# Second-level Winograd for the fourth product in later regions, and a new scheme for measuring A and B

A Trainium2 kernel in Tile, reviewed for correctness before it was run.

## The reference

~~~python
import numpy as np
def setup_inputs():
    m, k, n = 4096, 4096, 4096
    return {
        "a": np.random.randn(m, k).astype(np.float32),
        "b": np.random.randn(k, n).astype(np.float32),
        "alpha": np.float32(0.01),
    }
def reference(a: np.ndarray, b: np.ndarray, alpha: np.float32) -> np.ndarray:
    x = np.matmul(a, b)
    return np.where(x > 0, x, alpha * x)
import numpy as _np_drawn
_drawn = setup_inputs
def setup_inputs():
    _np_drawn.random.seed(242238721)
    return _drawn()
~~~

## The kernel before

This version passed the check below.

Parts that the change does not touch are left out, as marked.

~~~python
from contextlib import ExitStack
import concourse.bass as bass
import concourse.tile as tile
from concourse import mybir
from concourse._compat import with_exitstack
from concourse.masks import make_identity
P = 128
DT = mybir.dt.float16
BF16 = mybir.dt.bfloat16
FP32 = mybir.dt.float32
U32 = mybir.dt.uint32
SQUARE = mybir.ActivationFunctionType.Square
I32 = mybir.dt.int32
ADD = mybir.AluOpType.add
SUB = mybir.AluOpType.subtract
MULT = mybir.AluOpType.mult
MAX = mybir.AluOpType.max
MIN = mybir.AluOpType.min
LE = mybir.AluOpType.is_le
GE = mybir.AluOpType.is_ge
X = mybir.AxisListType.X
XY = mybir.AxisListType.XY
KC = 8
KW = KC * P
KU = 4
RUNS = [2, 1]
NT = 512
MT = 4
RM = MT * P
TURNS = [[0], [0, 1], [1, 2, 3], [2, 3]]
CACHED = 2
EVEN = 4.0
GREATEST = 1e7
LEAST = 1.0
# ... lines 35 to 42 left out
):
    nc = tc.nc
    M, K = a.shape
# ... lines 46 to 48 left out
    G = M // (2 * RM)
    J = N // (2 * NT)
    small_pool = ctx.enter_context(tc.tile_pool(name="small", bufs=1))
    a_pool = ctx.enter_context(tc.tile_pool(name="ablk", bufs=2))
    x_pool = ctx.enter_context(tc.tile_pool(name="x", bufs=3))
    b_pool = ctx.enter_context(tc.tile_pool(name="bblk", bufs=2))
    a16_pool = ctx.enter_context(tc.tile_pool(name="a16", bufs=3))
    c_pool = ctx.enter_context(tc.tile_pool(name="c", bufs=2))
    dram_pool = ctx.enter_context(tc.tile_pool(name="kept", bufs=1, space=bass.MemoryType.DRAM))
    psum_pool = ctx.enter_context(tc.tile_pool(name="psum", bufs=1, space=bass.MemoryType.PSUM))
    ident = small_pool.tile([P, P], DT, name="ident")
    make_identity(nc, ident)
    ctx.enter_context(tc.manual_schedule())
    w = small_pool.tile([P, NT], DT, name="w")
    nc.vector.memset(w, 0.0)
    x = small_pool.tile([P, 8], FP32, name="x")
    nc.vector.memset(x, 0.0)
    b_two = [x_pool.tile([P, KC // 2, 2 * NT], FP32, name="b_in", tag="x") for _ in range(2)]
    b_in = [b_two[c // 4][:, c % 4, :] for c in range(KC)]
    a_in = x_pool.tile([P, MT, KW], FP32, name="a_in", tag="x")
    per = KC // RUNS[0]
    src = b[:per * P, :2 * NT].rearrange("(p c) n -> p c n", p=P)
    half = per * P // 2
    nc.sync.dma_start(a_in[:, 0, :half], a[:P, :half])
    nc.scalar.dma_start(a_in[:, 0, half:2 * half], a[:P, half:2 * half])
    nc.scalar.dma_start(b_in[0][:, :NT], src[:, 0, :NT])
    nc.sync.dma_start(b_in[0][:, NT:], src[:, 0, NT:])
    nc.scalar.activation(x, x, SQUARE)
    wp = psum_pool.tile([P, NT], FP32, name="wp", tag="ps3")
    for _ in range(11):
        nc.tensor.matmul(wp, w[:, :P], w, start=True, stop=True)
    at = {}
    bt = {}
    def new_a(g, h, u):
        if (g, h, u) not in at:
            tag = f"a{h + 1}{u // 2 + 1}"
            at[g, h, u] = a_pool.tile([P, KC // 2, RM, 2], DT, name=tag, tag=tag)
        return at[g, h, u]
    def new_b(j, u, nt):
        if (j, u, nt) not in bt:
            tag = f"b{u // 2 + 1}{nt + 1}"
            bt[j, u, nt] = b_pool.tile([P, KC, NT], DT, name=tag, tag=tag)
        return bt[j, u, nt]
    def load_a(row, k0, kw, tiles, to, dt=DT):
        kc = kw // P
        held = []
        def fetch():
            a16 = a16_pool.tile([P, 4 * tiles, kw // 4], dt, name="a16")
            for q in range(4):
                src = a[row:row + tiles * P, k0 + q * kw // 4:k0 + (q + 1) * kw // 4]
                nc.gpsimd.dma_start(a16[32 * q:32 * q + 32], src.rearrange("(g i) w -> i g w", i=32))
            held.append(a16)
        def turn(t0=0, t1=tiles):
            parts = to(t0, t1)
            n = kc // 2 // len(parts)
            src = (held[0][:, 4 * t0:4 * t1, :].rearrange("p g w -> p (g w)").bitcast(U32)
                   .rearrange("p (g j c) -> p g c j", j=32, c=kc // 2))
            for i, part in enumerate(parts):
                nc.vector.transpose(
                    part.rearrange("p c m e -> p c (m e)").bitcast(U32)
                    .rearrange("p c (g i) -> p g c i", i=32),
                    src[:, :, i * n:(i + 1) * n, :],
                )
        return fetch, turn
    def pieces_a(g, h, u, urgent=False):
        if u >= 2 or g:
            return [whole_half(g, h, mt, u // 2) for mt in range(MT) if u % 2 == 0]
        tiles = 2 * RUNS[u]
        kw = KW // RUNS[u]
        def piece(mt, tiles, r):
            def to(t0, t1):
                rows = slice((mt + t0) * P, (mt + t1) * P)
                return [new_a(g, h, u)[:, r * kw // P // 2:(r + 1) * kw // P // 2, rows, :]]
            row = ((g * 2 + h) * MT + mt) * P
            return load_a(row, u * KW + r * kw, kw, tiles, to)
        pieces = [piece(mt, tiles, r) for mt in range(0, MT, tiles) for r in range(RUNS[u])]
        if urgent:
            pieces[:1] = [piece(mt, 2, 0) for mt in range(0, MT, 2)]
        return pieces
    def whole_half(g, h, mt, half):
        def to(t0, t1):
            rows = slice((mt + t0) * P, (mt + t1) * P)
            return [new_a(g, h, 2 * half + k)[:, :, rows, :] for k in range(2)]
        return load_a(((g * 2 + h) * MT + mt) * P, half * 2 * KW, 2 * KW, 1, to)
    def rows_of(mat, u, c, wide, whole):
        if u >= 2 or whole:
# ... lines 135 to 140 left out
        return mat[k0:k0 + per * P, :].rearrange("(p c) n -> p c n", p=P)[:, c % per:c % per + wide, :]
    def b_rows(j, u, c, wide, nt=None, whole=False):
        n0 = j * 2 * NT + (nt or 0) * NT
        return rows_of(b[:, n0:n0 + (2 * NT if nt is None else NT)], u, c, wide, whole)
    def load_b(j, u, c, wide, nt):
        nc.gpsimd.dma_start(new_b(j, u, nt)[:, c:c + wide, :], b_rows(j, u, c, wide, nt))
    def place(g, h, mt, j, nt):
        row = ((g * 2 + h) * MT + mt) * P
        col = (j * 2 + nt) * NT
        return out[row:row + P, col:col + NT]
    def plain(t):
        return t.rearrange("p c m e -> p (c m e)").rearrange("p (c m) -> p c m", c=KC)
    def a_cols(t, c, mt, is_plain=False):
        rows = slice(mt * P, (mt + 1) * P)
        return plain(t)[:, c, rows] if is_plain else t[:, c // 2, rows, c % 2]
    def new_bank(i):
        return psum_pool.tile([P, NT], FP32, name="ps", tag=f"ps{i}")
    stats = small_pool.tile([P, 3, 2, 16], FP32, name="stats")
    nc.gpsimd.memset(stats[:, 0], 0.0)
    nc.gpsimd.memset(stats[:, 1], 3e38)
    nc.gpsimd.memset(stats[:, 2], 0.0)
    class Measure:
        def __init__(self, which, parts, pairs, room=None):
            self.which, self.parts, self.pairs, self.room = which, parts, pairs, room
            self.held = []
        def place(self, n):
            if self.room is not None:
                return self.room[:, n]
            return a16_pool.tile([P, 2048], BF16, name="sq", tag="a16")
        def square(self, n):
            to = self.place(n)
            nc.scalar.activation(to, self.parts[n], SQUARE)
            self.held.append(to)
        def begin(self):
            for n in range(3):
                self.square(n)
        def end(self):
            total, *more = self.held
            nc.vector.tensor_add(total, total, more[0])
# ... lines 180 to 183 left out
    def fold(which, total, turned, pairs, weight=1.0):
# ... lines 185 to 190 left out
        r = small_pool.tile([P, 16], FP32, name="r")
# ... lines 192 to 201 left out
    class MeasureFirst(Measure):
        def end(self):
            for pairs, n in ((False, 0), (True, 2)):
                if n:
# ... lines 206 to 238 left out
    def leaky(t):
        nc.vector.scalar_tensor_tensor(t, t, alpha, t, op0=MULT, op1=MAX if alpha <= 1 else MIN)
    def spill(t, h, mt, banks):
        for nt in range(2):
            kept = part[h][:, mt, nt * NT:(nt + 1) * NT]
# ... lines 244 to 260 left out
    a_rounded = a_pool.tile([P, MT, KW], DT, name="a_rounded", tag="a22")
# ... lines 262 to 278 left out
    def turn_a(i, r, tiles):
# ... lines 280 to 283 left out
        else:
            tag = "ps7" if r else f"ps{4 + i}"
            turned = psum_pool.tile([P, per, 2 if r else 1, P], DT, name="turned", tag=tag)
# ... lines 287 to 308 left out
    def mm0(mt, c, nt, stop=False):
# ... lines 310 to 315 left out
        mm(banks[mt, nt], 0, 0, mt, nt, c, not started, stop)
    def work(keep=0):
        now = waiting[:len(waiting) - keep]
        del waiting[:len(now)]
        for nt in range(2):
            for mt, c in now:
# ... lines 322 to 347 left out
    room = x_pool.tile([P, 4, KC // 2 * RM], BF16, name="room", tag="x")
    part[0] = x_pool.tile([P, MT, 2 * NT], FP32, name="part", tag="x")
# ... lines 350 to 363 left out
    for i in range(1, len(steps)):
# ... lines 365 to 381 left out
        if first:
            banks = {(mt, nt): new_bank(2 * mt + nt) for mt in range(MT) for nt in range(2)}
            if h not in part:
                part[h] = x_pool.tile([P, MT, 2 * NT], FP32, name="part", tag="x")
# ... lines 386 to 399 left out
    kept = dram_pool.tile([2, KU * KW, NT], DT, name="kept")
    kept_t = {name: dram_pool.tile([2, P, KC * NT], DT, name=f"kept_{name}") for name in ("t3", "t2")}
    regions = [(0, j) for j in range(1, J)]
    regions += [(g, j) for g in range(1, G) for j in ([2, 0, 3, 1] if g == 2 else [2, 0, 1, 3])]
    def fetch_b(i, quads, ks):
        if i >= len(regions):
            return
        for half, nt in quads:
            for k in ks:
                fetch_unit(i, 2 * half + k, nt)
    def move_t(name, t, k, out, queue=nc.sync):
        ends = kept_t[name][k], t.rearrange("p c n -> p (c n)")
        queue.dma_start(*(ends if out else ends[::-1]))
    def fetch_unit(i, u, nt):
        g, j = regions[i]
        half = u // 2
        t = b_pool.tile([P, KC, NT], DT, name="b", tag=f"b{half + 1}{nt + 1}")
# ... lines 417 to 421 left out
        else:
            for c in range(0, KC, 4):
                nc.gpsimd.dma_start(t[:, c:c + 4, :], b_rows(j, u, c, 4, nt, g > 0))
            if j == CACHED:
                wide = KC // (RUNS + [1, 1])[u]
                for c in range(0, KC, wide):
                    nc.sync.dma_start(rows_of(kept[nt], u, c, wide, False), t[:, c:c + wide, :])
    have_b = {(0, u, nt): bt[1, u, nt] for u in range(2) for nt in range(2)}
    s = {}
    whole_s = {}
    first_a = at[0, 0, 0]
    def flat(t):
        if t is first_a:
            return plain(t).rearrange("p (c e) m -> p c m e", e=2)
        return t.rearrange("p c m e -> p (c m e)")
    def like(t, other):
        return t if other is first_a else t.rearrange("p c m e -> p (c m e)")
    def a_sum(to, x0, x1, op):
        if x0 is first_a or x1 is first_a:
            f = lambda t: flat(t) if t is first_a else t
        else:
            f = flat
        nc.vector.tensor_tensor(f(to), f(x0), f(x1), op)
    def new_s(g, name):
        t = whole_s[g, name] = x_pool.tile([P, 2, KC // 2, RM, 2], DT, name=name, tag="x")
# ... lines 447 to 449 left out
    def sum_a(g, name):
        blk = lambda h, half, k: at[g, h, 2 * half + k]
        if name != "s3" and (g, name, 0) not in s:
            new_s(g, name)
        for k in range(2):
            if name == "s1":
                a_sum(s[g, "s1", k], blk(1, 0, k), blk(1, 1, k), ADD)
            elif name == "s2":
                a_sum(s[g, "s2", k], s[g, "s1", k], blk(0, 0, k), SUB)
            elif name == "s3":
                s[g, "s3", k] = blk(1, 0, k)
                a_sum(s[g, "s3", k], blk(0, 0, k), blk(1, 0, k), SUB)
            else:
                a_sum(s[g, "s4", k], blk(0, 1, k), s[g, "s2", k], SUB)
    def operand(g, name, k):
        if name[0] == "s":
            return s[g, name, k]
        return at[g, int(name[1]) - 1, 2 * (int(name[2]) - 1) + k]
    def b_sum(to, x0, x1, op):
        f = lambda t: t.rearrange("p c n -> p (c n)")
        nc.vector.tensor_tensor(f(to), f(x0), f(x1), op)
    def measure(i, which, x, y, room=None):
        if which:
            tiles = [have_b[i, 2 * x + k, y] for k in range(2)]
        else:
            tiles = [at[regions[i][0], x, 2 * y + k] for k in range(2)]
        parts = halves(tiles[0]) + halves(tiles[1])
        if tiles[0] is first_a:
            return MeasureFirst(which, parts, None)
        return Measure(which, parts, not which, room)
    def judge(line):
        ends = small_pool.tile([P, 3, 2], FP32, name="ends")
        for n, op in enumerate((MAX, MIN, ADD)):
            nc.vector.tensor_reduce(ends[:, n], stats[:, n], axis=X, op=op)
        lines = dram_pool.tile([P, 6], FP32, name="lines")
        nc.sync.dma_start(lines, ends.rearrange("p n w -> p (n w)"))
        nc.sync.dma_start(line, lines.rearrange("p k -> (p k)").rearrange("(o k) -> o k", o=1))
        yield
        by = line.rearrange("o (p n w) -> o n w p", n=3, w=2)
        most, least, total, ok, more = (
            small_pool.tile([1, 2], FP32, name=name) for name in ("most", "least", "total", "ok", "more"))
        for t, n, op in ((most, 0, MAX), (least, 1, MIN), (total, 2, ADD)):
            nc.vector.tensor_reduce(t, by[:, n], axis=X, op=op)
        nc.vector.tensor_scalar(more, least, EVEN, None, op0=MULT)
        nc.vector.tensor_tensor(ok, most, more, LE)
        for t, limit, op in ((most, GREATEST, LE), (least, LEAST, GE), (total, 1e30, LE)):
            nc.vector.tensor_scalar(more, t, limit, None, op0=op)
            nc.vector.tensor_tensor(ok, ok, more, MULT)
        good = small_pool.tile([1, 1], I32, name="good")
        nc.vector.tensor_tensor(good, ok[:, :1], ok[:, 1:], MULT)
        yield good
    A11, A12, A22 = (0, 0, 0), (0, 0, 1), (0, 1, 1)
    B11, B12, B21, B22 = ((1, half, nt) for half in range(2) for nt in range(2))
    MEASURED = {
        (0, 1): (None, [A11], B12, B11), (0, 2): (B21, [B22, A22], B12, A12),
        (1, 0): (A12, [B22], None, None), (1, 1): (A22, [A11], None, None),
        (2, 0): (B21, [A12], None, None), (2, 3): (A22, [A11], None, None),
        (3, 0): (A12, [A22], None, None),
        (3, 1): (B21, [B22], None, None), (3, 3): (B21, [B22], None, None),
    }
    EARLY = {(1, 1): B11, (2, 0): B11, (2, 3): B11, (3, 0): B12, (3, 1): B12, (3, 3): A11}
    PRODUCTS = [("a11", 0, 0), ("a12", 1, 0), ("s2", 0, 0), ("s3", 0, 1), ("s1", 0, 0), ("a22", 1, 0), ("s4", 1, 1)]
    HALF = NT // 2
    QUARTER = KC * HALF
    kept_s2 = dram_pool.tile([2, P, KC * RM], DT, name="kept_s2")
    kept_q = {name: dram_pool.tile([4, P, QUARTER], DT, name=f"kept_q{name}") for name in ("a22", "s4")}
    side = 0
    def a_quarter(t):
        return t.rearrange("p (c m e) -> p c m e", m=HALF, e=2)
    def b_quarter(t):
        return t.rearrange("p (c n) -> p c n", n=HALF)
    def quarters_of_b(i, half, nt):
        return {(k, n): have_b[i, 2 * half + k, nt][:, :, n * HALF:(n + 1) * HALF]
                for k in range(2) for n in range(2)}
    def quarters_of_a(g, name):
        return {(h, k): operand(g, name, k)[:, :, h * HALF:(h + 1) * HALF, :] for h in range(2) for k in range(2)}
    def t3_of_b(y):
        nc.vector.tensor_tensor(y[0, 1], y[1, 1], y[0, 1], SUB)
    def sums_of_b(y, to, some=(2, 4, 1)):
        tt = nc.vector.tensor_tensor
        f = lambda n: b_quarter(to[n])
        if 2 in some:
            tt(f(2), y[0, 1], y[0, 0], ADD)
        if 4 in some:
            tt(f(4), y[1, 0], f(2), SUB)
        if 1 in some:
            tt(f(1), y[1, 1], f(2), SUB)
    def sums_of_a(g, name, room):
        x = {key: q.rearrange("p c m e -> p c (m e)") for key, q in quarters_of_a(g, name).items()}
        made = {}
        def make(n, x0, x1, op):
            made[n] = room(n)
            f = lambda t: made[t].rearrange("p (c m) -> p c m", m=2 * HALF) if isinstance(t, int) else x[t]
            nc.vector.tensor_tensor(f(n), f(x0), f(x1), op)
            nc.sync.dma_start(kept_q[name][n - 1], made[n])
        make(1, (1, 0), (1, 1), ADD)
        make(2, 1, (0, 0), SUB)
        make(3, (0, 0), (1, 0), SUB)
        make(4, (0, 1), 2, SUB)
    def load_sums(name, to, which, queue=nc.sync):
        for n in which:
            queue.dma_start(to[n], kept_q[name][n - 1])
    def quarter_product(xq, yq, to, first=False, by_row=False, banks=1):
        order = [(c, m) for c in range(KC) for m in range(2)]
        if by_row:
            order = [(c, m) for m in range(2) for c in range(KC)]
        for c, m in order:
            rows = slice(m * P, (m + 1) * P)
            nc.tensor.matmul(
                to[m], xq[:, c // 2, rows, c % 2], yq[:, c, :],
                start=first and c == 0 and m < banks, stop=c == KC - 1, skip_group_check=True,
            )
    def into(bank):
        return [bank[:, m * HALF:(m + 1) * HALF] for m in range(2)]
    def pair(bank):
        return bank.rearrange("p (m n) -> p m n", m=2)
    def new_a16(_=None):
        return a16_pool.tile([P, QUARTER], DT, name="q16", tag="a16")
    def load_s2(g, k, later=False):
        t = s[g, "s2", k]
        if later:
            nc.vector.memset(t[:, 0, :1, :1], 0.0)
        nc.sync.dma_start(t.rearrange("p c m e -> p (c m e)"), kept_s2[k])
    def keep_s2(g):
        for k in range(2):
            nc.sync.dma_start(kept_s2[k], s[g, "s2", k].rearrange("p c m e -> p (c m e)"))
    def next_a(g, h, half):
        made = [p for k in range(2) for p in pieces_a(g, h, 2 * half + k)]
        return made
    in_quarters = False
    for i, (g, j) in enumerate(regions):
        ks = (1, 0) if in_quarters else (0, 1)
        late_s2 = in_quarters
        final = i == len(regions) - 1
        turning = i + 1 < len(regions) and regions[i + 1][0] != g
        B = lambda half, nt, k: have_b[i, 2 * half + k, nt]
        ybank = 0 if i % 2 == 0 else 4
        zbank = 4 - ybank
        def product(n, banks, first):
            name, half, nt = PRODUCTS[n]
            todo = [(k, c) for k in ks for c in range(KC)]
            order = [(mt, k, c) for k, c in todo for mt in range(MT)]
            if n == 0 and late_s2:
                order = [(mt, k, c) for k in ks for mts in ((0, 1), (2, 3)) for c in range(KC) for mt in mts]
            for mt, k, c in order:
                t = operand(g, name, k)
                nc.tensor.matmul(
                    banks[mt], a_cols(t, c, mt, t is first_a), B(half, nt, k)[:, c, :],
                    start=first and (k, c) == todo[0], stop=(k, c) == todo[-1], skip_group_check=not first,
                )
        def new_c(side):
            pairs = [c_pool.tile([P, 2, NT], FP32, name="c", tag=f"c{side}") for _ in range(2)]
            return pairs, [pairs[mt // 2][:, mt % 2, :] for mt in range(MT)]
        def keep(banks, side):
            pairs, kept = new_c(side)
            for mt in range(MT):
                nc.scalar.copy(kept[mt], banks[mt])
            return pairs, kept
        def sixth_in_quarters(pairs, banks, v, y, tq, sq):
            b = quarters_of_b(i, 1, 0)
            x = quarters_of_a(g, "a22")
            one, other, third, fourth = banks
            t = lambda n: b_quarter(tq[n])
            sx = lambda n: a_quarter(sq[n])
            next_t, next_s = {}, {}
            y7 = quarters_of_b(i, 1, 1)
            def more(r, n, t):
                block = pairs[r][:, :, n * HALF:(n + 1) * HALF]
                nc.vector.tensor_add(block, pair(t), block)
            def following(n, room=None):
                next_s[n] = new_a16() if room is None else room
                load_sums("s4", next_s, (n,), nc.scalar)
            quarter_product(x[0, 0], b[0, 0], into(one), True)
            add(v[:2], y[:2])
            more(0, 0, one)
            add(v[2:], y[2:])
            quarter_product(sx(1), t(1), into(other), True)
            more(1, 1, other)
            following(4)
            next_t[2] = tq[1]
            quarter_product(x[0, 1], b[1, 0], into(fourth), True)
            leave(v, 1, 1)
            quarter_product(sx(2), t(2), into(one))
            following(2)
            more(0, 1, one)
            sums_of_b(y7, next_t, (2,))
            more(0, 0, fourth)
            quarter_product(sx(4), b[1, 1], into(other))
            following(1, sq[4])
            next_t[4] = tq[2]
            sums_of_b(y7, next_t, (4,))
            more(0, 1, other)
            quarter_product(sx(3), b[0, 1], into(one))
            following(3)
            more(1, 0, one)
            more(1, 1, one)
            quarter_product(x[1, 1], t(4), into(third), True)
            more(1, 0, third)
            next_t[1] = tq[4]
            sums_of_b(y7, next_t, (1,))
            return next_t, next_s
        def seventh_in_quarters(y, one, other, tq, sq):
            pairs, kept = new_c(side)
            b = quarters_of_b(i, 1, 1)
            x = quarters_of_a(g, "s4")
            t = lambda n: b_quarter(tq[n])
            sx = lambda n: a_quarter(sq[n])
            block = lambda r, n: pairs[r][:, :, n * HALF:(n + 1) * HALF]
            onto = lambda r, n: [y[2 * r + m][:, n * HALF:(n + 1) * HALF] for m in range(2)]
            quarter_product(x[0, 1], b[1, 0], onto(0, 0))
            quarter_product(x[0, 0], b[0, 0], into(one), True)
            nc.scalar.copy(block(0, 0), pair(one))
            quarter_product(sx(4), b[1, 1], onto(0, 1))
            quarter_product(x[1, 1], t(4), onto(1, 0))
            quarter_product(sx(2), t(2), into(one))
            nc.scalar.copy(block(0, 1), pair(one))
            quarter_product(sx(1), t(1), into(other), True)
            nc.vector.tensor_add(block(0, 1), pair(other), block(0, 1))
            quarter_product(sx(3), b[0, 1], into(one))
# ... lines 669 to 673 left out
            return kept
        def seventh_at_the_end(y, one, other, tq, sq, one_more):
            pairs, kept = new_c(side)
            b = quarters_of_b(i, 1, 1)
            x = quarters_of_a(g, "s4")
            t = lambda n: b_quarter(tq[n])
            sx = lambda n: a_quarter(sq[n])
            block = lambda r, n: pairs[r][:, :, n * HALF:(n + 1) * HALF]
            onto = lambda r, n: [y[2 * r + m][:, n * HALF:(n + 1) * HALF] for m in range(2)]
            ones = [bank[:, :HALF] for bank in (one, one_more)]
            def copies(n):
                for m in range(2):
                    nc.scalar.copy(kept[m][:, n * HALF:(n + 1) * HALF], ones[m])
            quarter_product(x[0, 0], b[0, 0], ones, True, banks=2)
            copies(0)
            quarter_product(sx(4), b[1, 1], onto(0, 1))
            quarter_product(sx(2), t(2), ones)
            copies(1)
            for mt in (2, 3):
                nc.scalar.copy(kept[mt][:, HALF:], y[mt][:, HALF:])
            quarter_product(sx(1), t(1), into(other), True)
            nc.vector.tensor_add(block(0, 1), pair(other), block(0, 1))
            nc.vector.tensor_add(block(1, 1), pair(other), block(1, 1))
            quarter_product(x[0, 1], b[1, 0], onto(0, 0))
            even = nc.values_load(good[0:1, 0:1], min_val=0, max_val=1)
            add(kept[:2], y[:2])
            leave(kept[:2], 0, 1)
            quarter_product(x[1, 1], t(4), onto(1, 0))
            for mt in (2, 3):
                nc.scalar.copy(kept[mt][:, :HALF], y[mt][:, :HALF])
            quarter_product(sx(3), b[0, 1], ones, by_row=True)
            for mt in (2, 3):
                both_halves = kept[mt].rearrange("p (h n) -> p h n", h=2)
                nc.vector.tensor_add(both_halves, ones[mt - 2].unsqueeze(1).to_broadcast([P, 2, HALF]), both_halves)
                leaky(kept[mt])
                last = place(g, 0, mt, j, 1), kept[mt]
                if mt == 2:
                    nc.sync.dma_start(*last)
            return even, last
        def add(acc, banks):
            for to, bank in zip(acc, banks):
                nc.vector.tensor_add(to, bank, to)
        def leave(acc, h, nt):
            for mt, t in enumerate(acc):
                leaky(t)
                nc.sync.dma_start(place(g, h, mt, j, nt), t)
        if i == 0:
            for u, nt in ((2, 0), (2, 1), (3, 0), (3, 1)):
                fetch_unit(0, u, nt)
            for to, kept_part in stores:
                nc.gpsimd.dma_start(to, kept_part)
            sum_a(g, "s1")
            sum_a(g, "s2")
        coming = {}
        if turning:
            for h in range(2):
                for half in range(2):
                    coming[h, half] = next_a(g + 1, h, half)
        def fetch_a(h, half, some=slice(None)):
            if turning:
                for fetch, turn in coming[h, half][some]:
                    fetch()
                    turn()
        y = [new_bank(ybank + mt) for mt in range(MT)]
        z = [new_bank(zbank + mt) for mt in range(MT)]
        middle, late_ones, fifth, sixth = MEASURED.get((g, j), (None, [], None, None))
        middle = middle and measure(i, *middle)
        late_ones = [measure(i, *x) for x in late_ones]
        first_of_group = i == 0 or regions[i - 1][0] != g
        in_quarters = g > 0 and not turning
        early = measure(i, *EARLY[g, j]) if (g, j) in EARLY else None
        if early:
            early.begin()
        if first_of_group and g:
            keep_s2(g)
        product(0, y, True)
        if early:
            early.end()
        if middle:
            middle.begin()
        have_t2 = g > 1 and j == CACHED
        if have_t2:
            for k in ks:
                t = have_b[i, k, 0] = b_pool.tile([P, KC, NT], DT, name="b", tag="b11")
                move_t("t2", t, k, False, nc.scalar)
        _, u1 = keep(y, side)
        for k in ks:
            if have_t2:
                break
            b_sum(B(0, 1, k), B(1, 1, k), B(0, 1, k), SUB)
            if late_s2 and k == ks[0]:
                load_s2(g, ks[1], True)
            b_sum(B(0, 0, k), B(0, 1, k), B(0, 0, k), ADD)
            if g == 1 and j == CACHED:
                move_t("t3", B(0, 1, k), k, True)
                move_t("t2", B(0, 0, k), k, True)
        if middle:
            middle.end()
        if first_of_group:
            sum_a(g, "s3")
            if g:
                sum_a(g, "s4")
        fetch_a(0, 0, slice(3 if g else None))
        product(1, z, True)
        add(u1, z)
        leave(u1, 0, 0)
        if g:
            fetch_a(0, 0, slice(3, None))
        for k in ks:
            b_sum(B(1, 0, k), B(1, 0, k), B(0, 0, k), SUB)
        if first_of_group and g:
            sums_of_a(g, "s4", new_a16)
        if not g:
            fetch_a(0, 1)
        product(2, y, False)
        if late_ones:
            late_ones[0].begin()
        u2_pairs, u2 = keep(y, 1 - side)
        for k in ks:
            b_sum(B(0, 0, k), B(1, 1, k), B(0, 0, k), SUB)
        if g:
            fetch_a(0, 1)
        if i == 0:
            sum_a(g, "s4")
        if late_ones:
            late_ones[0].end()
        if in_quarters:
            t = x_pool.tile([P, 4, QUARTER], DT, name="q", tag="x")
            tq, sq = {2: t[:, 0], 1: t[:, 1], 4: t[:, 2]}, {4: t[:, 3]}
        if in_quarters and first_of_group:
            sums_of_a(g, "a22", lambda n: sq.setdefault(n, sq[4] if n == 4 else new_a16()))
        elif in_quarters:
            for n in (1, 2, 3):
                sq[n] = new_a16()
            load_sums("a22", sq, (1, 2, 3, 4))
        z = [new_bank(zbank + mt) for mt in range(MT)]
        product(3, z, True)
        _, v = keep(z, side)
        fetch_b(i + 1, [(0, 1)], ks)
        fetch_a(1, 0)
        for m in late_ones[1:]:
            m.begin()
            m.end()
        if final:
            judged = judge(b_pool.tile([1, P * 6], FP32, name="line", tag="b12"))
            next(judged)
        if in_quarters:
            t3_of_b(quarters_of_b(i, 1, 0))
            sums_of_b(quarters_of_b(i, 1, 0), tq)
            t3_of_b(quarters_of_b(i, 1, 1))
            for mt in range(MT):
                nc.vector.tensor_add(u2[mt], u2[mt], v[mt])
            if final:
                good = next(judged)
        product(4, y, False)
        a21 = None
        if turning:
            new_s(g + 1, "s1")
            t = new_s(g + 1, "s2").rearrange("p k c m e -> p (k c m e)").bitcast(BF16)
            a21 = measure(i + 1, 0, 1, 0, t.rearrange("p (n w) -> p n w", n=4))
            a21.begin()
        if in_quarters:
            tq, sq = sixth_in_quarters(u2_pairs, [new_bank(zbank + mt) for mt in range(MT)], v, y, tq, sq)
        else:
            add(v, y)
            leave(v, 1, 1)
        if a21:
            a21.end()
        if fifth:
            fifth = measure(i + 1, *fifth)
            fifth.begin()
            fifth.end()
        fetch_b(i + 1, [(0, 0)], ks)
        if not in_quarters:
            product(5, z, False)
            add(u2[::-1], z[::-1])
        fetch_b(i + 1, [(1, 0)], (1, 0) if in_quarters else ks)
        fetch_a(1, 1, slice(3))
        leave(u2, 1, 0)
        if sixth:
            sixth = measure(i + sixth[0], *sixth)
            sixth.begin()
            sixth.end()
        fetch_a(1, 1, slice(3, None))
        if turning:
            for name in ("s1", "s2"):
                sum_a(g + 1, name)
        if in_quarters:
            rest = y, new_bank(zbank + 3), new_bank(zbank + 2), tq, sq
            if final:
                even, last = seventh_at_the_end(*rest, new_bank(zbank + 1))
            else:
                kept_c = seventh_in_quarters(*rest)
                fetch_b(i + 1, [(1, 1)], (1, 0))
                new_s(g, "s2")
                load_s2(g, 1)
                leave(kept_c, 0, 1)
        else:
            product(6, y, False)
            fetch_b(i + 1, [(1, 1)], ks)
            _, kept_c = new_c(side)
            for mt in range(MT):
                nc.scalar.copy(kept_c[mt], y[mt])
            leave(kept_c, 0, 1)
        side = 1 - side
    with tc.If(even == 1) as inputs:
        nc.sync.dma_start(*last)
    with inputs.Else():
        for m in range(M // RM):
            a_blocks = []
            for u in range(KU):
                t = a_pool.tile([P, KC // 2, RM, 2], BF16, name="a", tag=f"a{u // 2 + 1}{m % 2 + 1}")
                for mt in range(0, MT, 2):
                    to = lambda t0, t1: [t[:, :, (mt + t0) * P:(mt + t1) * P, :]]
                    fetch, turn = load_a((m * MT + mt) * P, u * KW, KW, 2, to, BF16)
                    fetch()
                    turn()
                a_blocks.append(t)
            for n in range(N // NT):
                banks = [new_bank(n % 2 * 4 + mt) for mt in range(MT)]
                cols = slice(n * NT, (n + 1) * NT)
                for u in range(KU):
                    t = b_pool.tile([P, KC, NT], BF16, name="b", tag=f"b{u // 2 + 1}{n % 2 + 1}")
# ... lines 897 to 904 left out
                for mt in range(MT):
                    t = c_pool.tile([P, 2, NT], FP32, name="c", tag=f"c{side}")[:, 0]
# ... lines 907 to 909 left out
_INS = ['a', 'b', 'alpha']
_OUTS = [((4096, 4096), 'float32')]
_NUMBERS = {'alpha': 0.009999999776482582}
def kernel(**inputs):
# ... lines 914 to 920 left out
    for name in _INS:
# ... lines 922 to 928 left out
        args.append(nc.dram_tensor(f"in_{name}_dram", a.shape, _mybir.dt.from_np(a.dtype), kind="ExternalInput").ap())
    for i, (shape, dtype) in enumerate(_OUTS):
        dt = _mybir.dt.from_np(_np.dtype(dtype))
        args.append(nc.dram_tensor(f"out_{i}_dram", shape, dt, kind="ExternalOutput").ap())
# ... lines 933 to 938 left out
~~~

## The change

In every region of groups 1 to 3 that is neither the first of its group nor a turning region, the fourth product (s3 times T3) becomes seven quarter products. Its A sums are made once per group, and three of the four live in the X21 quarters of a22, s4 and s3, which quarter products never read; those quarters are kept in DRAM and restored for the turning region. To free the a16 slots this needs, the next group's A is now measured while it is fetched, with a squared row sum on the scalar engine, and the measurements of B move to other regions.

~~~diff
--- before.py
+++ after.py
@@ -108,8 +108,9 @@
                     part.rearrange("p c m e -> p c (m e)").bitcast(U32)
                     .rearrange("p c (g i) -> p g c i", i=32),
                     src[:, :, i * n:(i + 1) * n, :],
                 )
+        turn.held = held
         return fetch, turn
     def pieces_a(g, h, u, urgent=False):
         if u >= 2 or g:
             return [whole_half(g, h, mt, u // 2) for mt in range(MT) if u % 2 == 0]
@@ -476,8 +477,18 @@
         parts = halves(tiles[0]) + halves(tiles[1])
         if tiles[0] is first_a:
             return MeasureFirst(which, parts, None)
         return Measure(which, parts, not which, room)
+    junk = small_pool.tile([P, NT], BF16, name="junk")
+    rows_made = []
+    def square_rows(piece, n, to):
+        for q in range(4):
+            nc.scalar.activation(junk, piece[:, q, :], SQUARE, accum_out=to[:, 4 * n + q:4 * n + q + 1])
+    def note_rows(but=0):
+        while len(rows_made) > but:
+            r = rows_made.pop(0)
+            for n, op in enumerate((MAX, MIN, ADD)):
+                nc.vector.tensor_tensor(stats[:, n, 0], stats[:, n, 0], r, op)
     def judge(line):
         ends = small_pool.tile([P, 3, 2], FP32, name="ends")
         for n, op in enumerate((MAX, MIN, ADD)):
             nc.vector.tensor_reduce(ends[:, n], stats[:, n], axis=X, op=op)
@@ -499,21 +510,21 @@
         nc.vector.tensor_tensor(good, ok[:, :1], ok[:, 1:], MULT)
         yield good
     A11, A12, A22 = (0, 0, 0), (0, 0, 1), (0, 1, 1)
     B11, B12, B21, B22 = ((1, half, nt) for half in range(2) for nt in range(2))
+    EARLY = {(1, 0): B11, (1, 1): B11, (2, 0): B12, (2, 3): B11, (3, 1): B12}
     MEASURED = {
         (0, 1): (None, [A11], B12, B11), (0, 2): (B21, [B22, A22], B12, A12),
-        (1, 0): (A12, [B22], None, None), (1, 1): (A22, [A11], None, None),
-        (2, 0): (B21, [A12], None, None), (2, 3): (A22, [A11], None, None),
-        (3, 0): (A12, [A22], None, None),
-        (3, 1): (B21, [B22], None, None), (3, 3): (B21, [B22], None, None),
+        (1, 1): (B21, [], None, None), (2, 0): (B22, [], None, None),
+        (3, 0): (B21, [], None, None), (3, 3): (B21, [], None, None),
     }
-    EARLY = {(1, 1): B11, (2, 0): B11, (2, 3): B11, (3, 0): B12, (3, 1): B12, (3, 3): A11}
+    IN_ROOM = {(1, 3): B22, (2, 1): B22}
     PRODUCTS = [("a11", 0, 0), ("a12", 1, 0), ("s2", 0, 0), ("s3", 0, 1), ("s1", 0, 0), ("a22", 1, 0), ("s4", 1, 1)]
     HALF = NT // 2
     QUARTER = KC * HALF
     kept_s2 = dram_pool.tile([2, P, KC * RM], DT, name="kept_s2")
-    kept_q = {name: dram_pool.tile([4, P, QUARTER], DT, name=f"kept_q{name}") for name in ("a22", "s4")}
+    kept_q = {name: dram_pool.tile([4, P, QUARTER], DT, name=f"kept_q{name}") for name in ("a22", "s4", "s3")}
+    kept_x21 = {name: dram_pool.tile([P, QUARTER], DT, name=f"kept_x{name}") for name in ("a22", "s4", "s3")}
     side = 0
     def a_quarter(t):
         return t.rearrange("p (c m e) -> p c m e", m=HALF, e=2)
     def b_quarter(t):
@@ -545,8 +556,26 @@
         make(1, (1, 0), (1, 1), ADD)
         make(2, 1, (0, 0), SUB)
         make(3, (0, 0), (1, 0), SUB)
         make(4, (0, 1), 2, SUB)
+    def x21(g, name):
+        return operand(g, name, 0)[:, :, HALF:, :]
+    def by_chunk(t):
+        return t.rearrange("p c m e -> p c (m e)") if len(t.shape) == 4 else t.rearrange("p (c m) -> p c m", m=2 * HALF)
+    def keep_x21(g, name):
+        if g < G - 1:
+            nc.sync.dma_start(by_chunk(kept_x21[name]), by_chunk(x21(g, name)))
+    def load_x21(room, kept):
+        for c in range(KC // 2):
+            nc.sync.dma_start(by_chunk(room)[:, c], by_chunk(kept)[:, c])
+    def sums_of_s3(g, rooms):
+        x = {key: by_chunk(q) for key, q in quarters_of_a(g, "s3").items()}
+        sx = {n: by_chunk(room) for n, room in rooms.items()}
+        sx[3] = by_chunk(new_a16())
+        for n, x0, x1, op in ((1, x[1, 0], x[1, 1], ADD), (3, x[0, 0], x[1, 0], SUB),
+                              (2, sx[1], x[0, 0], SUB), (4, x[0, 1], sx[2], SUB)):
+            nc.vector.tensor_tensor(sx[n], x0, x1, op)
+            nc.sync.dma_start(by_chunk(kept_q["s3"][n - 1]), sx[n])
     def load_sums(name, to, which, queue=nc.sync):
         for n in which:
             queue.dma_start(to[n], kept_q[name][n - 1])
     def quarter_product(xq, yq, to, first=False, by_row=False, banks=1):
@@ -604,8 +633,34 @@
             pairs, kept = new_c(side)
             for mt in range(MT):
                 nc.scalar.copy(kept[mt], banks[mt])
             return pairs, kept
+        def fourth_in_quarters(banks, tq, sx):
+            pairs, kept = new_c(side)
+            b = quarters_of_b(i, 0, 1)
+            x = quarters_of_a(g, "s3")
+            one, other, third, fourth = banks
+            t = lambda n: b_quarter(tq[n])
+            block = lambda r, n: pairs[r][:, :, n * HALF:(n + 1) * HALF]
+            def more(r, n, bank):
+                nc.vector.tensor_add(block(r, n), pair(bank), block(r, n))
+            quarter_product(x[0, 1], b[1, 0], into(fourth), True)
+            quarter_product(x[0, 0], b[0, 0], into(one), True)
+            nc.scalar.copy(block(0, 0), pair(one))
+            more(0, 0, fourth)
+            quarter_product(sx[4], b[1, 1], into(other), True)
+            nc.scalar.copy(block(0, 1), pair(other))
+            quarter_product(x[1, 1], t(4), into(third), True)
+            nc.scalar.copy(block(1, 0), pair(third))
+            quarter_product(sx[2], t(2), into(one))
+            more(0, 1, one)
+            quarter_product(sx[1], t(1), into(fourth), True)
+            nc.scalar.copy(block(1, 1), pair(fourth))
+            more(0, 1, fourth)
+            quarter_product(sx[3], b[0, 1], into(one))
+            more(1, 0, one)
+            more(1, 1, one)
+            return kept
         def sixth_in_quarters(pairs, banks, v, y, tq, sq):
             b = quarters_of_b(i, 1, 0)
             x = quarters_of_a(g, "a22")
             one, other, third, fourth = banks
@@ -729,35 +784,50 @@
             for h in range(2):
                 for half in range(2):
                     coming[h, half] = next_a(g + 1, h, half)
         def fetch_a(h, half, some=slice(None)):
-            if turning:
-                for fetch, turn in coming[h, half][some]:
-                    fetch()
-                    turn()
+            if not turning:
+                return
+            for n in range(MT)[some]:
+                if n == 0:
+                    coming["rows", h, half] = small_pool.tile([P, 16], FP32, name="rows", tag=f"rows{half}")
+                fetch, turn = coming[h, half][n]
+                fetch()
+                turn()
+                square_rows(turn.held[0], n, coming["rows", h, half])
+                if n == MT - 1:
+                    rows_made.append(coming["rows", h, half])
         y = [new_bank(ybank + mt) for mt in range(MT)]
         z = [new_bank(zbank + mt) for mt in range(MT)]
         middle, late_ones, fifth, sixth = MEASURED.get((g, j), (None, [], None, None))
         middle = middle and measure(i, *middle)
         late_ones = [measure(i, *x) for x in late_ones]
         first_of_group = i == 0 or regions[i - 1][0] != g
         in_quarters = g > 0 and not turning
+        in_fourth = in_quarters and not first_of_group
+        second_of_group = in_fourth and regions[i - 2][0] != g
+        if in_fourth:
+            rooms = {1: x21(g, "a22"), 2: x21(g, "s4"), 4: x21(g, "s3")}
         early = measure(i, *EARLY[g, j]) if (g, j) in EARLY else None
         if early:
             early.begin()
+        if second_of_group:
+            keep_x21(g, "s3")
         if first_of_group and g:
             keep_s2(g)
         product(0, y, True)
         if early:
             early.end()
-        if middle:
-            middle.begin()
+        if second_of_group:
+            sums_of_s3(g, rooms)
         have_t2 = g > 1 and j == CACHED
         if have_t2:
             for k in ks:
                 t = have_b[i, k, 0] = b_pool.tile([P, KC, NT], DT, name="b", tag="b11")
                 move_t("t2", t, k, False, nc.scalar)
         _, u1 = keep(y, side)
+        if middle:
+            middle.begin()
         for k in ks:
             if have_t2:
                 break
             b_sum(B(0, 1, k), B(1, 1, k), B(0, 1, k), SUB)
@@ -768,8 +838,15 @@
                 move_t("t3", B(0, 1, k), k, True)
                 move_t("t2", B(0, 0, k), k, True)
         if middle:
             middle.end()
+        if in_fourth and not second_of_group:
+            for n in (1, 2, 4):
+                load_x21(rooms[n], kept_q["s3"][n - 1])
+        if g and turning:
+            for name in ("s3", "a22", "s4"):
+                load_x21(x21(g, name), kept_x21[name])
+        note_rows()
         if first_of_group:
             sum_a(g, "s3")
             if g:
                 sum_a(g, "s4")
@@ -778,12 +855,17 @@
         add(u1, z)
         leave(u1, 0, 0)
         if g:
             fetch_a(0, 0, slice(3, None))
+        if in_fourth:
+            tq = {n: new_a16() for n in (2, 4, 1)}
+            t3_of_b(quarters_of_b(i, 0, 1))
+            sums_of_b(quarters_of_b(i, 0, 1), tq)
         for k in ks:
             b_sum(B(1, 0, k), B(1, 0, k), B(0, 0, k), SUB)
         if first_of_group and g:
             sums_of_a(g, "s4", new_a16)
+            keep_x21(g, "s4")
         if not g:
             fetch_a(0, 1)
         product(2, y, False)
         if late_ones:
@@ -792,26 +874,34 @@
         for k in ks:
             b_sum(B(0, 0, k), B(1, 1, k), B(0, 0, k), SUB)
         if g:
             fetch_a(0, 1)
+            note_rows(1)
         if i == 0:
             sum_a(g, "s4")
         if late_ones:
             late_ones[0].end()
         if in_quarters:
             t = x_pool.tile([P, 4, QUARTER], DT, name="q", tag="x")
-            tq, sq = {2: t[:, 0], 1: t[:, 1], 4: t[:, 2]}, {4: t[:, 3]}
+            if in_fourth:
+                load_sums("s3", {3: t[:, 3]}, (3,))
         if in_quarters and first_of_group:
+            sq = {4: t[:, 3]}
             sums_of_a(g, "a22", lambda n: sq.setdefault(n, sq[4] if n == 4 else new_a16()))
-        elif in_quarters:
-            for n in (1, 2, 3):
-                sq[n] = new_a16()
+            keep_x21(g, "a22")
+        z = [new_bank(zbank + mt) for mt in range(MT)]
+        if in_fourth:
+            v = fourth_in_quarters(z, tq, {**rooms, 3: a_quarter(t[:, 3])})
+            sq = {n: t[:, 3] if n == 4 else new_a16() for n in (1, 2, 3, 4)}
             load_sums("a22", sq, (1, 2, 3, 4))
-        z = [new_bank(zbank + mt) for mt in range(MT)]
-        product(3, z, True)
-        _, v = keep(z, side)
-        fetch_b(i + 1, [(0, 1)], ks)
+        else:
+            product(3, z, True)
+            _, v = keep(z, side)
+        if in_quarters:
+            tq = {2: t[:, 0], 1: t[:, 1], 4: t[:, 2]}
+        fetch_b(i + 1, [(0, 1)], (1, 0) if in_fourth else ks)
         fetch_a(1, 0)
+        note_rows(1)
         for m in late_ones[1:]:
             m.begin()
             m.end()
         if final:
@@ -825,21 +915,23 @@
                 nc.vector.tensor_add(u2[mt], u2[mt], v[mt])
             if final:
                 good = next(judged)
         product(4, y, False)
-        a21 = None
+        in_room = None
         if turning:
             new_s(g + 1, "s1")
             t = new_s(g + 1, "s2").rearrange("p k c m e -> p (k c m e)").bitcast(BF16)
-            a21 = measure(i + 1, 0, 1, 0, t.rearrange("p (n w) -> p n w", n=4))
-            a21.begin()
+            if (g, j) in IN_ROOM:
+                in_room = measure(i, *IN_ROOM[g, j], t.rearrange("p (n w) -> p n w", n=4))
+                in_room.begin()
         if in_quarters:
             tq, sq = sixth_in_quarters(u2_pairs, [new_bank(zbank + mt) for mt in range(MT)], v, y, tq, sq)
         else:
             add(v, y)
             leave(v, 1, 1)
-        if a21:
-            a21.end()
+        if in_room:
+            in_room.end()
+        note_rows()
         if fifth:
             fifth = measure(i + 1, *fifth)
             fifth.begin()
             fifth.end()
~~~

## The check

The check is the build for the chip, then a run in the instruction-level simulator with its race detector on. The run must end, and the outputs must be finite and agree with the reference within bounds. The ways it can end:

A. it passes
B. a data race: two accesses to the same memory (SBUF, PSUM or DRAM) that nothing orders, a PSUM bank conflict among them
C. a semaphore race: a wait that different increments can meet, or an increment or clear that is not ordered with a wait and can change what the wait sees
D. deadlock or hang: instructions wait on each other for ever, whether the build finds the cycle, the simulator stops, or the run times out
E. NaN or inf turns up in an output or on the way
F. wrong values: finite, but they differ from the reference by more than the check allows
G. a read of memory that was never written or still holds another tile's data, or an access out of bounds
H. the build refuses the kernel: no space, an operand or instruction that the hardware rules do not allow, or a check of the builder such as low-precision accumulation
I. the chip stops the program with an error

## The review, before the run

**Algebra of `fourth_in_quarters`.** `t3_of_b` turns y[0,1] into T3, and `sums_of_b` gives T2, -T4 and T1.
- Block (0,0) is P1+P2.
- Block (0,1) is P3 plus the bank holding P1+P6, plus P5.
- Block (1,0) is the -T4 product plus `one` after P7.
- Block (1,1) is P5 plus the same bank.

All four are right. `fourth` is restarted with `True` only after `more(0, 0, fourth)`. In each bank only the m=0, c=0 matmul starts, so the other half overwrites on cleared bits.

**X21 rooms.** `sums_of_s3` computes sums 1 and 3 before 4 overwrites X21 of s3. X21 of a22 and s4 was last read by `sums_of_a` in the group's first region, and `keep_x21` follows it. The turning regions of g=1 and g=2 reload all three before products 3, 5 and 6. Group 3 has no turning region, which matches `g < G - 1`. The reload in later fourth-in-quarters regions looks redundant but harmless. Layouts agree: c, then (m e), 4 x 512.

**a16 slots (3).** `tq` takes three after `middle.end()`. No `late_ones` remain for g > 0. `sq` takes three only after the quarter products that read `tq`. Safe.

**B tiles.** T3 is written into B12 after any B12 measurement. The fetch order (1, 0) matches k=1 being finished first. B22 is still raw when `IN_ROOM` squares it. Safe.

**Measurement scale.** The new row sums cover 512 elements in [P, 16]. By its tile sizes the older fold appears to do the same. If it does not, the bf16 branch would still give correct values.

**Space.** The large pools take about 204 KiB. `junk` adds 1 KiB, and the visible small tiles come to about 3 KiB in all. This is tight against the roughly 208 KiB usable that the Trainium skill's SBUF page gives, but it probably fits.

**Rows tiles: the place that deserves the least trust.** `small_pool` has `bufs=1`, and the tag is `f"rows{half}"`. So (h=0, half) and (h=1, half) share a single slot. A rows tile is released only after `note_rows` has read it.

For g > 0 the order works:
- `fetch_a(0, 0)` and `fetch_a(0, 1)` run, then `note_rows(1)` consumes rows0.
- `fetch_a(1, 0)` reuses rows0, then `note_rows(1)` consumes rows1.
- The unconditional `note_rows()` consumes the second rows0, and `fetch_a(1, 1)` reuses rows1.
- The next region's first `note_rows()` consumes that last one.

For g = 0, region (0, 3) also turns, because the next region is (1, 2). Its trip is different:
- The early `note_rows()` finds an empty list.
- `fetch_a(0, 0, slice(None))` fills and appends rows0.
- `if not g: fetch_a(0, 1)` fills and appends rows1.
- The next `note_rows(1)` sits under `if g:` and is skipped.
- `fetch_a(1, 0)` makes a new tile with tag `rows0`, and `square_rows` writes it. The first rows0 is still in `rows_made`, unread.
- The `note_rows(1)` that would read it comes only after the whole `fetch_a(1, 0)`.

The code runs under `tc.manual_schedule()`, so engine order appears to follow the code. The cycle then closes as follows:
- The scalar engine's first square for (1, 0) waits for the rows0 slot.
- That slot waits for the vector engine's `tensor_tensor` on the old rows0.
- In vector order that instruction stands behind the transpose of piece 3.
- Piece 3 needs a fourth a16 tile, and pieces 0 to 2 hold all three slots.
- Those slots cannot be freed, because `square_rows` also reads them and is blocked.

Only a scheduler that moved the vector notes ahead of the blocked transpose would escape. The rest of the kernel places every reuse after the last use in code order, as far as its lines are printed here, which suggests it cannot rely on such moves. The slot deadlock should be found at build.

Chances: A 14%, B 2%, C 1%, D 70%, E 1%, F 2%, G 4%, H 5%, I 1%.

Forecast: D.

## The result

The version deadlocked.

~~~text
DeadlockException: Deadlock detected!
Tile rows_2688 (needed by I-2698, InstActivation from kernel.py::485) is waiting for a slot of tag 'rows0' of pool 'small' (bufs=1); all of that tag's slots are held by rows_2366.
Tile a16_2724 (needed by I-2725, InstDMACopy from kernel.py::99) is waiting for a slot of tag 'a16' (without tag= or offset=, a tile's tag is its name) of pool 'a16' (bufs=3); all of that tag's slots are held by a16_2689, a16_2702, a16_2713.
If the tiles on a line above must be live at the same time, raise bufs= for their tag or give some of them another tag.
  line 1025, in kernel: with _tile.TileContext(nc) as tc:
~~~

## The repair

A later version passed the same check. Against the failing version:

~~~diff
--- before.py
+++ after.py
@@ -869,19 +869,19 @@
             fetch_a(0, 1)
         product(2, y, False)
         if late_ones:
             late_ones[0].begin()
         u2_pairs, u2 = keep(y, 1 - side)
         for k in ks:
             b_sum(B(0, 0, k), B(1, 1, k), B(0, 0, k), SUB)
         if g:
             fetch_a(0, 1)
-            note_rows(1)
+        note_rows(1)
         if i == 0:
             sum_a(g, "s4")
         if late_ones:
             late_ones[0].end()
         if in_quarters:
             t = x_pool.tile([P, 4, QUARTER], DT, name="q", tag="x")
             if in_fourth:
                 load_sums("s3", {3: t[:, 3]}, (3,))
         if in_quarters and first_of_group:
~~~

## Why

**The lines.** `small_pool` has `bufs=1`, and the row-sum tile is made with `tag=f"rows{half}"`. The tag leaves out `h`, so `fetch_a(0, 0)` and `fetch_a(1, 0)` share one slot. The first tile must therefore be read by `note_rows` before the second is written. The note that should do this, `note_rows(1)`, stood under `if g:`.

**The trip.** Region (0, 3) is the first turning region, since (1, 2) follows it, and it has `g` = 0. Its code order is:

1. The unconditional `note_rows()` finds an empty list.
2. `fetch_a(0, 0)` writes the first rows0, and `fetch_a(0, 1)` under `if not g:` writes rows1.
3. `note_rows(1)` under `if g:` is skipped.
4. `fetch_a(1, 0)` makes a second rows0 and runs four pieces.
5. Only then does the next `note_rows(1)` emit the vector instructions that read the first rows0.

**The numbers fit this call.** A piece of `whole_half` makes one a16 tile, four DMAs, two transposes and four squares, 11 numbers in all. The first piece also makes two A tiles, so it takes 13. From a16_2689 the steps to 2702, 2713 and 2724 are 13, 11 and 11. These are pieces 0 to 3, made directly after rows_2688. I-2698 is then piece 0's first square, and I-2725 is piece 3's first DMA.

From rows_2366 to rows_2688 there are 322 numbers. The printed code of region (0, 3) accounts for 318. The remaining 4 fall to `fetch_b`, part of which is left out above. This agrees with rows_2366 being the tile of `fetch_a(0, 0)`.

**The cycle.**

- Rows0: the holder rows_2366 comes first in code order and the waiter I-2698 later. The holder's last readers, the notes, come later still. The scalar engine waits at I-2698 for those vector instructions.
- The notes stand behind piece 3's transposes on the vector engine, and the transposes need I-2725's data.
- a16: the holders a16_2689, a16_2702 and a16_2713 come first and the waiter I-2725 later. The holders' last readers are the squares, which come before the waiter in code order. They are stuck at and behind I-2698.

So scalar waits for vector, vector for a DMA, and the DMA for scalar. The tool prints the two slot waits. The link between them, the vector order, comes from the code under `tc.manual_schedule()`.

**The repair.** It moves one line, `note_rows(1)`, out of `if g:`. In region (0, 3) the list then holds two entries. The note pops the first and emits its three `tensor_tensor` reads before `fetch_a(1, 0)` appears. The slot now has its last reader ahead of its next writer. The later `note_rows(1)` pops rows1 before `fetch_a(1, 1)` reuses that slot.

For `g` > 0 the line runs where it ran before. In the other regions of group 0 the list is empty and nothing is emitted. This is a cure: the same statistics are folded in the same order, with only the fold of the first rows0 moved earlier, and that version passed. The repair has no unrelated lines.

**Not settled.** A tag that also names `h` should break the cycle, as should a fourth a16 slot (both not run). With four slots the vector engine could pass piece 3 and reach the notes. Whether the extra slot would fit was not shown.

The rest of the change, `fourth_in_quarters` and the X21 rooms included, plays no part. The passing version keeps all of it.

## On a chip

The build stops, so no program reaches a chip. If the same order were emitted with the slot waits as semaphore waits, it should hang (not run): the Trainium skill's PSUM page describes the ScalarE and VectorE queues as strict FIFO, so neither engine could step past its blocked instruction. The dependency circle itself rests on the code and the tool message.

## The review in hindsight

The review was right in both letter and mechanism. The deciding step was to walk the rows tiles separately for `g` > 0 and for `g` = 0, after noting that "(h=0, half) and (h=1, half) share a single slot". The `g` > 0 walk closes cleanly. A reader who stopped there would have passed the version.

It also carried the chain past the rows slot. A late note alone need not deadlock, because the transposes do not depend on rows0. The review counted four pieces against three a16 slots and saw that the blocked squares keep those slots. The tool's two lines name exactly these two waits.

One sentence rests on the printed code alone: "The rest of the kernel places every reuse after the last use in code order". Many lines are left out above, so for those this could not be checked. It served only as support for the view that the scheduler would not move the notes forward, and the result does not depend on it.

## What to carry to other kernels

When a change adds a tile on a tag with one slot, list the tag's writes and the last read of each tile in code order, for every trip and every branch. A release that stands under a condition needs its own walk with the condition false. When the next writer precedes the last reader of the old tile, follow what the reader's engine must finish first, and count the slots of the other pools on that path: here three a16 slots for four pieces closed the circle.
